# A change to a kernel

A Trainium2 kernel in raw Bass. Each change is traced through the code before it is run; then its result is given, and at the end why.

## The inputs

From the reference program:

~~~python
D_MODEL = 4096
BATCH = 1
SEQ = 256
DEPTH = 1
D_MIX = D_MODEL
W_CONV = D_MIX // 2
CONV_GROUPS = 16
CONV_K = 3
N_HEADS = 16
HEAD_DIM = (D_MIX - W_CONV) // N_HEADS
N_KV = 4
GQA = N_HEADS // N_KV
W_ATT = N_HEADS * HEAD_DIM
W_KV = N_KV * HEAD_DIM
L_CMP = 32
D_CMP = 16
L_SLC = 64
N_SEL = 16
N_LOCAL = 2
WIN = 512
Q_BLOCK = 128
SEL_Q_CHUNK = 32
N_BRANCH = 3
DEEPNORM_ALPHA = (2 * DEPTH) ** 0.25
DEEPNORM_BETA = (8 * DEPTH) ** -0.25
LN_EPS = 1e-5
NEG = -1e30
BIG = 1e9
SPLIT_SIZES = (W_CONV, W_CONV, W_CONV, W_CONV,
               W_ATT,
               W_KV, W_KV, W_KV, W_KV, W_KV, W_KV,
               W_ATT,
               N_HEADS * N_BRANCH)
N_IN = sum(SPLIT_SIZES)
kernel_name = "hymba_conv_nsa_deepnorm"
_drawn_inputs = setup_inputs
def setup_inputs(seed: int = 0) -> dict:
    key = jax.random.key(seed)
    ks = jax.random.split(key, 12)
    f32 = jnp.float32
    def nrm(k, shape, s):
        return jax.random.normal(k, shape, f32) * s
    return {
        "x": nrm(ks[0], (BATCH, SEQ, D_MODEL), 1.0),
        "w_in": nrm(ks[1], (DEPTH, D_MODEL, N_IN), D_MODEL ** -0.5),
        "conv_w": nrm(ks[2], (DEPTH, CONV_K, W_CONV), CONV_K ** -0.5),
        "cmp_pos_k": nrm(ks[3], (DEPTH, L_CMP, HEAD_DIM), 0.2),
        "cmp_w1_k": nrm(ks[4], (DEPTH, L_CMP * HEAD_DIM, HEAD_DIM), (L_CMP * HEAD_DIM) ** -0.5),
        "cmp_w2_k": nrm(ks[5], (DEPTH, HEAD_DIM, HEAD_DIM), HEAD_DIM ** -0.5),
        "cmp_pos_v": nrm(ks[6], (DEPTH, L_CMP, HEAD_DIM), 0.2),
        "cmp_w1_v": nrm(ks[7], (DEPTH, L_CMP * HEAD_DIM, HEAD_DIM), (L_CMP * HEAD_DIM) ** -0.5),
        "cmp_w2_v": nrm(ks[8], (DEPTH, HEAD_DIM, HEAD_DIM), HEAD_DIM ** -0.5),
        "w_out": nrm(ks[9], (DEPTH, D_MIX, D_MODEL), D_MIX ** -0.5 * DEEPNORM_BETA),
        "ln_g": 1.0 + nrm(ks[10], (DEPTH, D_MODEL), 0.02),
        "ln_b": nrm(ks[11], (DEPTH, D_MODEL), 0.02),
    }
def setup_inputs(seed=0):
    import zlib
    import numpy as np
    out = dict(_drawn_inputs(seed))
    spreads = {}
    factors = {'cmp_pos_k': 8.0,
     'cmp_w1_k': 5.151,
     'cmp_w2_k': 5.103,
     'cmp_pos_v': 5.001,
     'ln_g': 2.853,
     'ln_b': 2.87}
    for name, (base, spread) in spreads.items():
        noise = np.random.default_rng([zlib.crc32(name.encode()), seed]).standard_normal(out[name].shape)
        drawn = base * np.exp(spread * noise) if base else spread * noise
        out[name] = __import__('jax').numpy.asarray(drawn.astype(out[name].dtype))
    for name, factor in factors.items():
        out[name] = (out[name] * factor).astype(out[name].dtype)
    return out
~~~

## The kernel

This version passes the check below. Parts that the changes do not touch are left out, as marked.

~~~python
from contextlib import ExitStack
import numpy as np
import concourse.bass as bass
from concourse import mybir
F32 = mybir.dt.float32
F32R = mybir.dt.float32r
BF16 = mybir.dt.bfloat16
ALU = mybir.AluOpType
ACT = mybir.ActivationFunctionType
AX = mybir.AxisListType
P = 128
D = 4096
T = 256
TT = T // P
KT = D // P
W = 512
WC = 2048
HD = 128
NKV = 4
GQA = 4
WKV = NKV * HD
LC, DC = 32, 16
NC = T // DC - LC // DC + 1
SCALE = float(HD) ** -0.5
ALPHA = 2.0 ** 0.25
EPS = 1e-5
NEG = -1e30
C_H, C_BG, C_CG, C_ZC, C_Q = (WC * i for i in range(5))
C_KCMP = 5 * WC
C_VCMP = C_KCMP + WKV
C_KV = C_VCMP + WKV
C_ZA = C_KV + 4 * WKV
C_GATE = C_ZA + WC
NG = 48
GK = 2
GC = KT // GK
RING = 4
AHEAD = RING - 1
MLP_K = GC + 10
GATE0 = 2 * GC + 4
MLP_V = GATE0 + 3
PRO = GATE0 + 8
XP = GC
XA = 2
XS = 8
CH = 7
TURN = CH * GC
OUT0 = PRO + NKV * TURN
NOUT = D // W
LAST = OUT0 + NOUT * GC
assert TURN % RING == 0 and GC % RING == 0
ZA, KV, Q, H, CG, ZC, BG = range(CH)
PAIR = (1, 0, 1, 0, 1, 0, 2)
I_S, I_T, I_V, PERIOD = 57, 60, 65, 10
I_U = CH * GC - 15
TQ = 32
NQ = P // TQ
CP = 16
COLS = {ZA: C_ZA, Q: C_Q, H: C_H, CG: C_CG, ZC: C_ZC, BG: C_BG}
FIN = TT * NOUT
FIN_P = (1, 4, 6)
NP, NV = len(FIN_P), NOUT - len(FIN_P)
FB = 6
STORES = ((0, 2, 1, 3, 4, 5, 6, 7), (0, 2, 3, 1, 5, 4, 7, 6))
LOW = 32
RA = LOW + 2
def by_pool(i):
    return i % NOUT in FIN_P
def finished(i):
    return sum(1 for k in range(i + 1) if by_pool(k) == by_pool(i))
class Signal:
    def __init__(self, sem, per=0, before=0):
        self.sem, self.per, self.before = sem, per, before
    def at(self, g, k):
        return g * self.per + (self.before + k)
def chunk_done(g, c):
    return g * TURN + (PRO + GC * (c + 1))
def landed_at(n, g=0, per=TURN):
    first, twice = PRO + KV * GC, GC // RING
    if n >= OUT0:
        extra, again = NKV * twice, 0
    else:
        extra, again = min(max((n - first) // RING + 1, 0), twice), twice
    return g * (16 * (per // RING + again)) + 16 * (n // RING + 1 + extra)
def build(nc, x, w_in, conv_w, pos_k, w1_k, w2_k, pos_v, w1_v, w2_v, w_out, ln_g, ln_b, out):
# ... lines 86 to 88 left out
    with ExitStack() as ctx:
        top = [(nc.sbuf_base + 31) // 32 * 32]
        def region(kib):
            at = top[0]
            top[0] += int(kib * 1024)
            return at
        def place(name, shape, dt, at):
            return nc.alloc_sbuf_tensor_at(name, shape, dt, offset=at)
        def own(name, shape, dt):
            size = int(np.prod(shape[1:])) * (2 if dt == BF16 else 4)
            return place(name, shape, dt, region((size + 31) // 32 * 32 / 1024))
        r_x = region(64)
        xt_hi = place("xt_hi", [P, KT, T], F32R, r_x)
        xt_lo = place("xt_lo", [P, KT, T], F32R, r_x + 32 * 1024)
# ... lines 103 to 111 left out
        raw = [own(f"raw{i}", [P, GK * W], F32) for i in range(RING)]
        parts = [own(f"parts{i}", [P, 2, GK * W], F32R) for i in range(RING)]
        w_hi, w_lo = ([w[:, i, :] for w in parts] for i in range(2))
# ... lines 115 to 123 left out
        q_lo = place("q_lo", [P, GQA, T], F32R, r_q)
        q_hi = own("q_hi", [P, GQA, T], F32R)
        z_t = own("z_t", [P, GQA, T], F32)
        r_prob = top[0]
        prob = own("prob", [P, 2, 3, P], F32)
        p_t = own("p_t", [P, 2, 3, P], F32)
        pc_t = own("pc_t", [P, T], F32)
        conv = place("conv", [P, 4, T], F32, r_prob)
        att = own("att", [P, T], F32)
        ident = own("ident", [P, P], F32)
        causal = own("causal", [P, P], F32)
        c_neg = own("c_neg", [P, TT, NC], F32)
        c_ok = own("c_ok", [P, TT, NC], F32)
        taps = own("taps", [P, 3, 16], F32)
        taps_g = own("taps_g", [P, 3, 4], F32)
        gates = own("gates", [P, TT, NG], F32)
        gates_g = own("gates_g", [P, TT, GQA * 3], F32)
        kc = own("kc", [P, NKV, DC], F32)
        vc = own("vc", [P, NKV, HD], F32)
        vc_g = own("vc_g", [P, HD], F32)
        sc = own("sc", [P, TT, NC], F32)
        ec = own("ec", [P, TT, TQ], F32)
        c_max = own("c_max", [P, TT], F32)
        s_max = own("s_max", [P, TT, 2], F32)
        s_neg = own("s_neg", [P, TT, 2], F32)
        s_sum = own("s_sum", [P, TT, 3], F32)
# ... lines 150 to 170 left out
        bank = [ctx.enter_context(nc.psum_tensor(f"bank{i}", [P, W], F32)) for i in range(8)]
        def sem(name):
            return ctx.enter_context(nc.semaphore(name))
        landed = [sem(f"landed{i}") for i in range(RING)]
        s_hi = sem("s_hi")
        s_lo = sem("s_lo")
# ... lines 177 to 184 left out
        a_ps, a_h, a_l = sem("a_ps"), sem("a_h"), sem("a_l")
        a_pad = sem("a_pad")
        ec_0 = sem("ec_0")
        hid_4_in, hid_ps, hid_in = sem("hid_4_in"), sem("hid_ps"), sem("hid_in")
        gate_t_in, gates_ps, gates_in = sem("gate_t_in"), sem("gates_ps"), sem("gates_in")
        kc_ps, kc_in, vc_ps, vc_in = sem("kc_ps"), sem("kc_in"), sem("vc_ps"), sem("vc_in")
        group_in = Signal(sem("group_in"), 5)
        g_tok = Signal(sem("g_tok"), 2)
        g_in = Signal(sem("g_in"), 1)
        y_in = Signal(sem("y_in"), 2)
        y_hi = Signal(sem("y_hi"), 2)
        y_lo = Signal(sem("y_lo"), 2)
        za_tok = Signal(sem("za_tok"), 2)
# ... lines 198 to 205 left out
        mask_v = Signal(sem("mask_v"), 5 * GQA)
        mx_v = Signal(sem("mx_v"), 4 * GQA)
        neg_v = Signal(sem("neg_v"), 2 * GQA)
        exp_in = Signal(sem("exp_in"), GQA)
        rcp_v = Signal(sem("rcp_v"), 3 * GQA)
        p_in = Signal(sem("p_in"), 2 * GQA)
        pt_in = Signal(sem("pt_in"), GQA)
        o_ps = Signal(sem("o_ps"), GQA)
        o_in = Signal(sem("o_in"), GQA)
        o_hi = Signal(sem("o_hi"), GQA)
        o_lo = Signal(sem("o_lo"), GQA)
        h_tok = Signal(sem("h_tok"), 2)
        u_tok = Signal(sem("u_tok"), 2)
# ... lines 219 to 240 left out
        def as_f32(ap):
            return ap.bitcast(F32)
        def a_block(i, part, b):
            h, g0 = b // 2, b % 2 * 2
            src = bank[4 + b][:, :].rearrange("p (g t) -> p g t", g=2)
            return a_t[:, i, h, part, g0:g0 + 2, 0:T - h * DC], src[:, :, h * DC:T]
        def scores_of(t, b):
            if t == 0:
                at = b * (CP + P) + CP
                return bank[4][:, at:at + P]
            return bank[5][:, CP:CP + T] if b == 0 else bank[7][:, 0:T]
        @block.sync
        def _(sp):
            def load(slot, src, shape):
                k, c = shape
                dst = raw[slot][:, 0:k * c].rearrange("p (k c) -> p k c", k=k)
                sp.dma_start(dst, src).then_inc(landed[slot], 16)
            def rows(w, r0, n, c0, width):
                return w[bass.ds(r0, n * P), bass.ds(c0, width)].rearrange("(k p) c -> p k c", p=P)
# ... lines 260 to 272 left out
            def x_piece(q):
                cols = slice(q * D // XP, (q + 1) * D // XP)
                sp.dma_start(x_tok[:, :, cols], x[:, cols].rearrange("(t p) c -> p t c", p=P)
                             ).then_inc(x_in[q % XS], 16)
# ... lines 277 to 316 left out
        def _(pool):
# ... lines 318 to 338 left out
            for i in range(2):
                for part in range(2):
                    pool.memset(as_f32(a_t[:, i, 1, part, :, T - DC:T]), 0.0).then_inc(a_pad, 1)
            for half in range(2):
                pool.wait_ge(s_const, 4 + half)
                pool.affine_select(out=fold[:, :], in_=fold[:, :], compare_op=ALU.not_equal, fill=1.0,
                                   base=-half * (P // 2), pattern=[[-1, P // 2]], channel_multiplier=1
                                   ).then_inc(s_const, 1)
            pool.wait_ge(kc_in, 1)
            pool.wait_ge(vc_in, 1)
            pool.wait_ge(gates_in, 1)
            pool.wait_ge(taps_in, 1)
            with pool.Fori(0, NKV) as g:
                pool.wait_ge(cv.sem, cv.at(g, 0))
                for dst, src in ((keys[:, 0, 0:CP], kc[:, bass.ds(g, 1), :]),
                                 (keys[:, 1, 0:CP], kc[:, bass.ds(g, 1), :]),
                                 (vc_g[0:NC, :], vc[0:NC, bass.ds(g, 1), :])):
                    pool.tensor_copy(dst, src.rearrange("p a n -> p (a n)")).then_inc(group_in.sem, 1)
                pool.tensor_copy(taps_g[:, :, :], taps[:, :, bass.ds(g * 4, 4)]).then_inc(group_in.sem, 1)
                pool.tensor_copy(gates_g[:, :, :], gates[:, :, bass.ds(g * (3 * GQA), 3 * GQA)]
                                 ).then_inc(group_in.sem, 1)
            pool.wait_ge(s_used, OUT0)
            pool.dma_start(gamma[:, :], ln_g.to_broadcast([P, D])).then_inc(norm_in, 16)
            def residual(c0, b):
                pool.dma_start(x_res[b][:, :, :], x[:, bass.ds(c0, W)].rearrange("(t p) c -> p t c", p=P)
                               ).then_inc(res_in[b], 16)
            def times_gamma(c0, t):
                v = y[:, t, bass.ds(c0, W)]
                pool.tensor_tensor(v, v, gamma[:, bass.ds(c0, W)], ALU.mult).then_inc(y_gamma, 1)
            def affine_rows(half):
                cols = slice(half * D // 2, (half + 1) * D // 2)
                for row, n, src in ((0, 2, ln_g), (2, 1, ln_b), (LOW, 1, ln_g), (LOW + 1, 1, ln_b)):
                    pool.dma_start(affine_raw[row:row + n, :], src[:, cols].to_broadcast([n, D // 2])
                                   ).then_inc(affine_raw_in, 16)
# ... lines 373 to 395 left out
            for t in range(TT):
                pool.wait_ge(y_stat, 2 * NOUT - 1 + t)
                times_gamma((NOUT - 1) * W, t)
                for k in range(NP):
# ... lines 400 to 402 left out
                    v = y[:, t, FIN_P[k] * W:(FIN_P[k] + 1) * W]
                    pool.tensor_tensor(v, v, offset[:, k, :], ALU.add).then_inc(n_out_p, 1)
        @block.scalar
        def _(act):
            def split(n, g=0, per=TURN):
                s = n % RING
                act.wait_ge(landed[s], landed_at(n, g, per))
                if n >= RING:
                    act.wait_ge(s_used, g * per + (n - AHEAD))
                act.activation(w_hi[s][:, :], raw[s][:, :], ACT.Copy).then_inc(s_hi, 1)
            def x_high(q):
                act.wait_ge(xt_ps, q + 1)
                act.activation(xt_hi[:, GK * q:GK * (q + 1), :], bank[4 + q % 4][:, :].rearrange(
                    "p (k t) -> p k t", k=GK), ACT.Copy).then_inc(xt_h, 1)
            def a_high(i):
                for b in range(4):
                    act.wait_ge(a_ps, 4 * i + b + 1)
                    dst, src = a_block(i, 0, b)
                    act.activation(dst, src, ACT.Copy).then_inc(a_h, 1)
            for n in range(AHEAD):
                split(n)
                if n == 0:
                    x_high(0)
            for i in range(PRO):
# ... lines 427 to 436 left out
                split(i + AHEAD)
            act.wait_ge(s_used, PRO)
            act.activation(gate_t[:, :], bank[0][:, 0:T], ACT.Copy).then_inc(gate_t_in, 1)
            act.wait_ge(hid_ps, 2)
            act.activation(hid[:, 1].rearrange("p g n -> p (g n)"), bank[3][:, 0:64],
                           ACT.Silu).then_inc(hid_in, 1)
            act.wait_ge(gates_ps, 1)
            act.activation(gates[:, :, :], bank[1][:, 0:T].rearrange("p (t c) -> p t c", t=TT)[:, :, P - NG:P],
                           ACT.Sigmoid).then_inc(gates_in, 1)
            def evacuate(dst, func, c, g, done):
                act.wait_ge(s_used, chunk_done(g, c))
                for t in range(TT):
                    act.activation(dst[:, t, :], bank[2 * PAIR[c] + t][:, :], func
                                   ).then_inc(done.sem, 1)
            with act.Fori(0, NKV) as g:
                for i in range(TURN):
                    if i == 5:
                        for b in range(2):
                            act.wait_ge(y_in.sem, y_in.at(g, b + 1))
                            act.activation(mix_hi[:, bass.ds(g * 4 + (12 + 2 * b), 2), :],
                                           conv[:, 2 * b:2 * b + 2, :], ACT.Copy).then_inc(y_hi.sem, 1)
                    if i == GC * (ZA + 1):
                        act.wait_ge(cv.sem, cv.at(g, 0))
# ... lines 460 to 465 left out
                    for first, ready, src, dst, done in ((GC * (KV + 1) + 6, k_in, keys, keys_hi, k_hi),
                                                         (GC * (Q + 1) + 6, q_in, q_t, q_hi, q_h)):
                        if i == first:
                            act.wait_ge(ready.sem, ready.at(g, 1))
                            if src is keys:
                                act.wait_ge(group_in.sem, group_in.at(g, 5))
                            act.activation(dst[:, :, :], src[:, :, :], ACT.Copy).then_inc(done.sem, 1)
                    for r in range(GQA):
                        if i == I_S + PERIOD * r:
# ... lines 475 to 477 left out
                                for b in range(2):
                                    last = act.activation(
                                        prob[:, b, t:2 * t + 1, :].rearrange("p k c -> p (k c)"),
                                        scores_of(t, b), ACT.Exp, scale=SCALE, bias=s_neg[:, t, b:b + 1],
                                        accum_out=s_sum[:, t, b + 1:b + 2])
                            last.then_inc(exp_in.sem, 1)
                        if i == I_V + PERIOD * r:
                            act.wait_ge(o_in.sem, o_in.at(g, r + 1))
                            act.activation(mix_hi[:, bass.ds(g * 4 + r, 1), :].rearrange("p a t -> p (a t)"),
                                           att[:, :], ACT.Copy).then_inc(o_hi.sem, 1)
                    if i == GC * (H + 1):
                        act.wait_ge(q_in.sem, q_in.at(g, 1))
                        evacuate(tok_a, ACT.Copy, H, g, h_tok)
# ... lines 491 to 493 left out
            for i in range(GC):
                if i == 5:
                    for b in range(2):
                        act.wait_ge(y_in.sem, y_in.at(NKV, b + 1))
                        act.activation(mix_hi[:, KT - 4 + 2 * b:KT - 2 + 2 * b, :],
                                       conv[:, 2 * b:2 * b + 2, :], ACT.Copy).then_inc(y_hi.sem, 1)
                split(OUT0 + i + AHEAD)
            def affine_high(half):
                act.wait_ge(affine_raw_in, 64 * (half + 1))
                act.activation(affine[:, half * D // 2:(half + 1) * D // 2], affine_raw[:, :], ACT.Copy
                               ).then_inc(affine_hi, 1)
# ... lines 505 to 511 left out
            def deviation(t):
                act.wait_ge(mv_in, t + 1)
                act.activation(std[:, t:t + 1], mv[:, t, 1:2], ACT.Sqrt, bias=eps[:, :]).then_inc(std_in, 1)
            for t in range(TT):
                deviation(t)
                act.wait_ge(terms_ps, t + 1)
                act.activation(terms_t[:, t, :], bank[0][0:RA, 0:P], ACT.Copy).then_inc(terms_t_in, 1)
                for k in range(NP):
                    i = t * NOUT + FIN_P[k]
                    v = y[:, t, FIN_P[k] * W:(FIN_P[k] + 1) * W]
                    if k == 0:
                        act.wait_ge(y_gamma, 2 * NOUT - 2)
                        act.wait_ge(rstd_in, t + 1)
                    act.activation(v, v, ACT.Copy, scale=rstd[:, t:t + 1]).then_inc(scaled, 1)
                    act.wait_ge(offset_ps, i + 1)
                    if t:
                        act.wait_ge(n_out_p, (t - 1) * NP + k + 1)
                    act.activation(offset[:, k, :], bank[2 + i % FB][:, :], ACT.Copy
                                   ).then_inc(offset_in, 1)
        @block.vector
        def _(dve):
            def split(n, g=0, per=TURN, width=GK * W):
                s = n % RING
                dve.wait_ge(s_hi, g * per + (n + 1))
                dve.tensor_tensor(w_lo[s][:, 0:width], raw[s][:, 0:width], as_f32(w_hi[s][:, 0:width]),
                                  ALU.subtract).then_inc(s_lo, 1)
            def low(dst, src, high, done):
                dve.tensor_tensor(dst, src, as_f32(high), ALU.subtract).then_inc(done, 1)
            def x_low(q):
                dve.wait_ge(xt_h, q + 1)
                rows = slice(GK * q, GK * (q + 1))
                low(xt_lo[:, rows, :], bank[4 + q % 4][:, :].rearrange("p (k t) -> p k t", k=GK),
                    xt_hi[:, rows, :], xt_l)
            def a_low(i):
                for b in range(4):
                    dve.wait_ge(a_h, 4 * i + b + 1)
                    dst, src = a_block(i, 1, b)
                    low(dst, src, a_block(i, 0, b)[0], a_l)
            def a_tokens(i):
                for t in range(TT):
                    dve.wait_ge(s_used, (GC, GATE0)[i])
                    for h in range(2):
                        last = dve.tensor_tensor(
                            a_tok[:, i, h, t, :].rearrange("p (g d) -> p g d", g=NKV),
                            bank[2 * i + t][:, :].rearrange("p (g d) -> p g d", g=NKV),
                            pos_sb[:, i, h:h + 1, :].to_broadcast([P, NKV, HD]), ALU.add)
                        last.then_inc(a_in, 1)
            dve.memset(conv[:, :, :], 0.0).then_inc(cv.sem, 1)
            for t in range(TT):
                dve.memset(tok_b[:, t, :], 0.0).then_inc(zc_tok.sem, 1)
            dve.memset(ec[:, :, :], 0.0).then_inc(ec_0, 1)
            for n in range(AHEAD):
                split(n)
                if n == 0:
                    x_low(0)
            for i in range(PRO):
                if i < XP - 1:
                    x_low(i + 1)
# ... lines 570 to 589 left out
                    a_low(1)
                if i == MLP_V + 4:
                    dve.wait_ge(s_used, i)
                    dve.tensor_copy(hid_4[:, 1].rearrange("p l e -> p (l e)"), bank[2][:, 0:2 * HD]
                                    ).then_inc(hid_4_in, 1)
                split(i + AHEAD)
            dve.wait_ge(vc_ps, 1)
            dve.tensor_copy(vc[0:NC, :, :], bank[7][0:NC, :].rearrange("p (g d) -> p g d", g=NKV)
                            ).then_inc(vc_in, 1)
            def gate(g):
                dve.wait_ge(s_used, chunk_done(g, -1))
                dve.wait_ge(zc_tok.sem, zc_tok.at(g, 0))
                for t in range(TT):
                    dve.tensor_tensor(tok_b[:, t, :], bank[4 + t][:, :], tok_b[:, t, :], ALU.mult
                                      ).then_inc(g_tok.sem, 1)
            def quarter(a):
                return slice(TQ * a, TQ * (a + 1))
            def features(dst, src, a):
                for c in range(NQ):
                    last = dve.transpose(
                        dst[quarter(c)].rearrange("p f (t n) -> p t f n", t=TT)[:, :, :, quarter(a)],
                        src[quarter(a)][:, :, :, quarter(c)])
                return last
            def blocks_of(tok):
                return tok[:, :, :].rearrange("p t (f c) -> p t f c", c=P)
            def conv_gate(g, a):
                if a == 0:
                    dve.wait_ge(g_tok.sem, g_tok.at(g, 2))
                last = features(q_t, blocks_of(tok_b), a)
                if a == NQ - 1:
                    last.then_inc(g_in.sem, 1)
            def conv_out(g):
                dve.wait_ge(cv.sem, cv.at(g, 0))
                dve.wait_ge(g_in.sem, g_in.at(g, 1))
                for b in range(2):
                    v = conv[:, 2 * b:2 * b + 2, :]
                    dve.tensor_tensor(v, q_t[:, 2 * b:2 * b + 2, :], v, ALU.mult).then_inc(y_in.sem, 1)
            def conv_low(g, block0):
                for b in range(2):
                    dve.wait_ge(y_hi.sem, y_hi.at(g, b + 1))
                    at = bass.ds(block0 + 2 * b, 2)
                    low(mix_lo[:, at, :], conv[:, 2 * b:2 * b + 2, :], mix_hi[:, at, :], y_lo.sem)
            with dve.Fori(0, NKV) as g:
                for i in range(TURN):
# ... lines 634 to 658 left out
                    for r in range(GQA):
# ... lines 660 to 705 left out
                                last.then_inc(p_in.sem, 1)
                        a = i - (I_T + PERIOD * r)
                        if a == 0:
                            dve.wait_ge(ec_0, 1)
                            dve.wait_ge(p_in.sem, p_in.at(g, 2 * r + 2))
                        if 0 <= a < NQ:
                            dve.transpose(pc_t[0:TQ].rearrange("p (t n) -> p t n", t=TT)[:, :, quarter(a)],
                                          ec[quarter(a)])
                            for c in range(NQ):
                                last = dve.transpose(
                                    p_t[quarter(c)].rearrange("p b k n -> p (b k) n")[:, :, quarter(a)],
                                    prob[quarter(a)].rearrange("p b k n -> p (b k) n")[:, :, quarter(c)])
                        if a == NQ - 1:
                            last.then_inc(pt_in.sem, 1)
                        if i == I_V + PERIOD * r:
                            dve.wait_ge(o_ps.sem, o_ps.at(g, r + 1))
                            dve.wait_ge(z_in.sem, z_in.at(g, 1))
                            dve.tensor_tensor(att[:, :], bank[6][:, 0:T], z_t[:, r, :], ALU.mult
                                              ).then_inc(o_in.sem, 1)
                        if i == I_V + PERIOD * r + 1:
                            dve.wait_ge(o_hi.sem, o_hi.at(g, r + 1))
# ... lines 727 to 756 left out
            def tile_sums(c, b, t):
                dve.scalar_tensor_tensor(out=y[:, t, bass.ds(c * W, W)], in0=x_res[b][:, t, :],
                                         scalar=ALPHA, in1=bank[2 * (1 - b) + t][:, :],
                                         op0=ALU.mult, op1=ALU.add).then_inc(y_sum, 1)
            def tile_stats(c, t, sums):
                dve.wait_ge(y_sum, sums)
                st = stats[:, t, bass.ds(c, 1), :].rearrange("p a s -> p (a s)")
                dve.bn_stats(st, y[:, t, bass.ds(c * W, W)]).then_inc(y_stat, 1)
            def chunk_sums(c, b, loads, done, before):
                dve.wait_ge(s_used, done)
                dve.wait_ge(res_in[b], loads)
                for t in range(TT):
                    tile_sums(c, b, t)
                for t in range(TT):
                    tile_stats(c, t, before + (t + 1))
# ... lines 772 to 783 left out
            def affine_low(half):
                v = affine[LOW:RA, half * D // 2:(half + 1) * D // 2]
                dve.wait_ge(affine_hi, half + 1)
                low(v, affine_raw[LOW:RA, :], v, affine_lo)
# ... lines 788 to 799 left out
            def mean_var(t):
                tile_sums(NOUT - 1, 1, t)
                tile_stats(NOUT - 1, t, 4 + 2 * (NOUT - 1) + t + 1)
                dve.wait_ge(y_stat, 2 * NOUT - 1 + t)
                dve.bn_aggr(mv[:, t, :], stats[:, t, :, :].rearrange("p c s -> p (c s)")
                            ).then_inc(mv_in, 1)
            def scale_shift(t):
                dve.wait_ge(std_in, t + 1)
                dve.reciprocal(rstd[:, t:t + 1], std[:, t:t + 1]).then_inc(rstd_in, 1)
                dve.wait_ge(rstd_in, t + 1)
                for dst, n in ((shift[:, t:t + 1], 1), (terms[:, t, 0:RA:LOW].bitcast(F32R), 2)):
                    dve.scalar_tensor_tensor(out=dst, in0=mv[:, t, 0:1].to_broadcast([P, n]), scalar=-1.0,
                                             in1=rstd[:, t:t + 1].to_broadcast([P, n]),
                                             op0=ALU.mult, op1=ALU.mult).then_inc(shift_in, 1)
                dve.wait_ge(shift_in, 2 * t + 2)
                dve.tensor_tensor(terms[:, t, 1:2], shift[:, t:t + 1], terms[:, t, 0:1], ALU.subtract
                                  ).then_inc(terms_in, 1)
            def finish(i):
                t, c = divmod(i, NOUT)
                v = y[:, t, c * W:(c + 1) * W]
                dve.wait_ge(y_gamma, 2 * NOUT - 2 if c < NOUT - 1 else 2 * NOUT - 1 + t)
                dve.wait_ge(offset_ps, i + 1)
                dve.scalar_tensor_tensor(out=v, in0=v, scalar=rstd[:, t:t + 1], in1=bank[2 + i % FB][:, :],
                                         op0=ALU.mult, op1=ALU.add).then_inc(n_out_v, 1)
# ... lines 824 to 837 left out
        def _(pe):
            def granule(n, hi, lo, k0, pair, first, last, rows=range(GK), tokens=range(TT)):
                s = n % RING
                for k in rows:
                    wh, wl = w_hi[s][:, k * W:(k + 1) * W], w_lo[s][:, k * W:(k + 1) * W]
                    for t in tokens:
                        xh, xl = (m[:, k0 + k, t * P:(t + 1) * P] for m in (hi, lo))
                        acc = bank[2 * pair + t][:, :]
                        pe.matmul(acc, xh, wl, start=first and k == 0, stop=False)
                        pe.matmul(acc, xh, wh, start=False, stop=False)
                        mm = pe.matmul(acc, xl, wh, start=False, stop=last and k == GK - 1)
                return mm
            def transpose(dst, src):
                rows = src.shape[0]
                return pe.transpose(dst, src, ident[0:rows, 0:rows])
            def x_transposes(q):
                pe.wait_ge(x_in[q % XS], 16 * (q // XS + 1))
                if q >= 4:
                    pe.wait_ge(xt_l, q - 3)
                for k in range(GK):
                    for t in range(TT):
                        kt = GK * q + k
                        last = transpose(bank[4 + q % 4][:, k * T + t * P:k * T + (t + 1) * P],
                                         x_tok[:, t, kt * P:(kt + 1) * P])
                last.then_inc(xt_ps, 1)
# ... lines 863 to 876 left out
            def chunk_granules(base, g, per, hi, lo, pair, steps):
                for j in range(GC):
                    steps(j)
                    n = base + j
                    if base == GC and n >= MLP_K:
                        n += 4
                    pe.wait_ge(s_lo, g * per + (n + 1))
                    granule(n, hi, lo, GK * j, pair, j == 0, j == GC - 1).then_inc(s_used, 1)
            pe.wait_ge(s_const, 1)
            x_transposes(0)
            def chunk0_steps(j):
                if j < XP - 1:
                    x_transposes(j + 1)
                pe.wait_ge(xt_l, j + 1)
            def mlp(i, j, acc):
                n = (MLP_K, MLP_V)[i] + j
                pe.wait_ge(s_lo, n + 1)
                pe.wait_ge(a_l, 4 * i + 4)
                for k in range(8):
                    h, at = divmod(8 * j + k, DC)
                    tokens = a_t[:, i, h].rearrange("p l g t -> p l (g t)")[:, :, at:NKV * T:DC]
                    mm = pe.matmul(acc.rearrange("p (l e) -> p l e", l=2), tokens,
                                   parts[n % RING][:, :, k * HD:(k + 1) * HD],
                                   start=j == 0 and k == 0, stop=j == 3 and k == 7)
                mm.then_inc(s_used, 1)
            def sum_parts(i, acc):
                pe.wait_ge(hid_4_in, i + 1)
                pe.matmul(acc, hid_4[:, i, 0, :], fold[:, :], start=True, stop=False)
                pe.matmul(acc, hid_4[:, i, 1, :], fold[:, :], start=False, stop=True).then_inc(hid_ps, 1)
            def chunk1_steps(j):
                i = GC + j + (4 if j >= MLP_K - GC else 0)
# ... lines 908 to 920 left out
                if i == MLP_K + 8:
                    pe.wait_ge(hid_in, 1)
                    pe.matmul(bank[1][:, 384:448], w2_sb[:, 0, :], hid[:, 0].rearrange("p g n -> p (g n)"),
                              start=True, stop=True).then_inc(kc_ps, 1)
            def gate_granule(n):
                pe.wait_ge(s_lo, n + 1)
                j = n - GATE0 - (4 if n >= MLP_V else 0)
                for k in range(8):
                    wh, wl = (m[n % RING][:, k * P:(k + 1) * P] for m in (w_hi, w_lo))
                    xh, xl = (m[:, 8 * j + k, :] for m in (xt_hi, xt_lo))
                    acc = bank[0][:, 0:T]
                    pe.matmul(acc, wh, xl, start=j == 0 and k == 0, stop=False)
                    pe.matmul(acc, wh, xh, start=False, stop=False)
                    mm = pe.matmul(acc, wl, xh, start=False, stop=j == 3 and k == 7)
                mm.then_inc(s_used, 1)
            chunk_granules(0, 0, 0, xt_hi, xt_lo, 0, chunk0_steps)
            chunk_granules(GC, 0, 0, xt_hi, xt_lo, 1, chunk1_steps)
            gate_granule(GATE0)
            a_transposes(1)
            gate_granule(GATE0 + 1)
# ... lines 941 to 946 left out
            for t in range(TT):
                last = transpose(bank[1][:, t * P:(t + 1) * P], gate_t[:, t * P:(t + 1) * P])
            last.then_inc(gates_ps, 1)
            pe.wait_ge(hid_in, 2)
            for g in range(NKV):
                mm = pe.matmul(bank[7][0:NC, g * HD:(g + 1) * HD], hid[:, 1, g, 0:NC], w2_sb[:, 1, :],
                               start=True, stop=True)
            mm.then_inc(vc_ps, 1)
            def group_steps(g, i):
                if i == 0:
                    pe.wait_ge(cv.sem, cv.at(g, 0))
                if i == GC * KV:
                    pe.wait_ge(gates_in, 1)
                    pe.wait_ge(zc_tok.sem, zc_tok.at(g, 0))
                if i == GC * Q:
# ... lines 962 to 965 left out
                    pe.wait_ge(q_tok.sem, q_tok.at(g, 2))
                for r in range(GQA):
                    if i == I_S + PERIOD * r:
                        if r:
                            pe.wait_ge(exp_in.sem, exp_in.at(g, r))
                        else:
                            pe.wait_ge(g_tok.sem, g_tok.at(g, 2))
                            pe.wait_ge(k_lo.sem, k_lo.at(g, 1))
                            pe.wait_ge(q_l.sem, q_l.at(g, 1))
                        first = bank[4][:, 0:2 * (CP + P)].rearrange("p (b k) -> p b k", b=2)
                        for t, acc, at in ((0, first, (slice(0, 2), slice(0, CP + P))),
                                           (1, bank[5][:, 0:CP + T], (0, slice(0, CP + T))),
                                           (1, bank[7][:, 0:T], (1, slice(CP, CP + T)))):
# ... lines 979 to 981 left out
                            pe.matmul(acc, qh, kh, start=False, stop=False)
                            mm = pe.matmul(acc, ql, kh, start=False, stop=True)
                            if at[0] != 0:
                                mm.then_inc(s_ps.sem, 1)
                    if i == I_V + PERIOD * r:
                        pe.wait_ge(pt_in.sem, pt_in.at(g, r + 1))
                        if r:
                            pe.wait_ge(o_in.sem, o_in.at(g, r))
                        acc = bank[6][:, 0:T]
                        pe.matmul(acc, vc_g[0:NC, :], pc_t[0:NC, :], start=True, stop=False)
                        for b in range(2):
                            v = tok_b[:, :, (2 * b + 1) * P:(2 * b + 2) * P]
                            pe.matmul(acc, v[:, 0, :], p_t[:, b, 0:2, :].rearrange("p k n -> p (k n)"),
                                      start=False, stop=False)
                            mm = pe.matmul(acc[:, P:T], v[:, 1, :], p_t[:, b, 2, :], start=False, stop=b == 1)
                        mm.then_inc(o_ps.sem, 1)
                if i == GC * ZC:
                    pe.wait_ge(h_tok.sem, h_tok.at(g, 2))
                if i == GC * BG:
                    pe.wait_ge(exp_in.sem, exp_in.at(g, GQA))
            pe.wait_ge(vc_in, 1)
            with pe.Fori(0, NKV) as g:
                for c in range(CH):
                    chunk_granules(PRO + c * GC, g, TURN, xt_hi, xt_lo, PAIR[c],
                                   lambda j, c=c: group_steps(g, c * GC + j))
            def first_steps(j):
                if j == 0:
                    pe.wait_ge(cv.sem, cv.at(NKV, 0))
                if j == 14:
                    pe.wait_ge(y_lo.sem, y_lo.at(NKV, 2))
            def second_steps(j):
                if j == 0:
                    pe.wait_ge(zc_tok.sem, zc_tok.at(NKV, 0))
            def no_steps(j):
                pass
# ... lines 1017 to 1029 left out
            def last_granule(j, rows, t):
                return granule(LAST - GC + j, mix_hi, mix_lo, GK * j, 0, False, j == GC - 1, rows, (t,))
            def terms_transpose(t):
                pe.wait_ge(terms_in, t + 1)
                if t:
                    pe.wait_ge(terms_t_in, t)
                transpose(bank[0][0:RA, 0:P], terms[:, t, :]).then_inc(terms_ps, 1)
            def offsets(blocks):
                for i in blocks:
                    t, c = divmod(i, NOUT)
                    if i >= FB:
                        if by_pool(i - FB):
                            pe.wait_ge(offset_in, finished(i - FB))
                        else:
                            pe.wait_ge(n_out_v, finished(i - FB))
                    pe.matmul(bank[2 + i % FB][:, :], terms_t[:, t, :], affine[:, c * W:(c + 1) * W],
                              start=True, stop=True).then_inc(offset_ps, 1)
# ... lines 1047 to 1067 left out
NAMES = ["x", "w_in", "conv_w", "cmp_pos_k", "cmp_w1_k", "cmp_w2_k", "cmp_pos_v", "cmp_w1_v",
         "cmp_w2_v", "w_out", "ln_g", "ln_b"]
def kernel(**inputs):
# ... lines 1071 to 1074 left out
    for name in NAMES:
        a = np.ascontiguousarray(inputs[name])
        arrays[f"in_{name}"] = a
        args.append(nc.dram_tensor(f"in_{name}", a.shape, mybir.dt.from_np(a.dtype),
                                   kind="ExternalInput").ap())
    o = nc.dram_tensor("out_y", (1, T, D), F32, kind="ExternalOutput").ap()
# ... lines 1081 to 1083 left out
~~~

## The check

Each version is built for the chip and then run in the instruction-level simulator with its race detector on. The run must end, and the outputs must be finite and agree with the reference within bounds. A version can fail by a data race, a semaphore race, a deadlock, NaN or inf, wrong values, a read of memory that it has not written, or a refusal by the build. The simulator fills memory that was never written with NaN and refuses most reads of bytes that still belong to an earlier tile.

## Change 1, to the kernel above

~~~diff
--- before.py
+++ after.py
@@ -32,6 +32,7 @@
 C_ZA = C_KV + 4 * WKV
 C_GATE = C_ZA + WC
 NG = 48
+GW = P // 2
 GK = 2
 GC = KT // GK
 RING = 4
@@ -51,7 +52,7 @@
 assert TURN % RING == 0 and GC % RING == 0
 ZA, KV, Q, H, CG, ZC, BG = range(CH)
 PAIR = (1, 0, 1, 0, 1, 0, 2)
-I_S, I_T, I_V, PERIOD = 57, 60, 65, 10
+I_S, I_T, I_V, PERIOD = 57, 60, 66, 10
 I_U = CH * GC - 15
 TQ = 32
 NQ = P // TQ
@@ -68,6 +69,8 @@
     return i % NOUT in FIN_P
 def finished(i):
     return sum(1 for k in range(i + 1) if by_pool(k) == by_pool(i))
+def is_gate(n):
+    return GATE0 <= n < MLP_V or MLP_V + 4 <= n < PRO
 class Signal:
     def __init__(self, sem, per=0, before=0):
         self.sem, self.per, self.before = sem, per, before
@@ -127,7 +130,8 @@
         r_prob = top[0]
         prob = own("prob", [P, 2, 3, P], F32)
         p_t = own("p_t", [P, 2, 3, P], F32)
-        pc_t = own("pc_t", [P, T], F32)
+        pc_s = own("pc_s", [P, T], F32R)
+        pc_t = place("pc_t", [P, T], F32, top[0] - T * 4)
         conv = place("conv", [P, 4, T], F32, r_prob)
         att = own("att", [P, T], F32)
         ident = own("ident", [P, P], F32)
@@ -139,8 +143,8 @@
         gates = own("gates", [P, TT, NG], F32)
         gates_g = own("gates_g", [P, TT, GQA * 3], F32)
         kc = own("kc", [P, NKV, DC], F32)
-        vc = own("vc", [P, NKV, HD], F32)
-        vc_g = own("vc_g", [P, HD], F32)
+        vc = own("vc", [P, NKV, HD], F32R)
+        vc_g = own("vc_g", [P, HD], F32R)
         sc = own("sc", [P, TT, NC], F32)
         ec = own("ec", [P, TT, TQ], F32)
         c_max = own("c_max", [P, TT], F32)
@@ -188,6 +192,8 @@
         hid_4_in, hid_ps, hid_in = sem("hid_4_in"), sem("hid_ps"), sem("hid_in")
         gate_t_in, gates_ps, gates_in = sem("gate_t_in"), sem("gates_ps"), sem("gates_in")
         kc_ps, kc_in, vc_ps, vc_in = sem("kc_ps"), sem("kc_in"), sem("vc_ps"), sem("vc_in")
+        vc_0, vc_h = sem("vc_0"), sem("vc_h")
+        gate_sum_1, gate_sum = sem("gate_sum_1"), sem("gate_sum")
         group_in = Signal(sem("group_in"), 5)
         g_tok = Signal(sem("g_tok"), 2)
         g_in = Signal(sem("g_in"), 1)
@@ -209,6 +215,7 @@
         exp_in = Signal(sem("exp_in"), GQA)
         rcp_v = Signal(sem("rcp_v"), 3 * GQA)
         p_in = Signal(sem("p_in"), 2 * GQA)
+        pc_h, pc_l = Signal(sem("pc_h"), 2 * GQA), Signal(sem("pc_l"), GQA)
         pt_in = Signal(sem("pt_in"), GQA)
         o_ps = Signal(sem("o_ps"), GQA)
         o_in = Signal(sem("o_in"), GQA)
@@ -346,13 +353,14 @@
                                    ).then_inc(s_const, 1)
             pool.wait_ge(kc_in, 1)
             pool.wait_ge(vc_in, 1)
+            pool.wait_ge(vc_h, 2)
             pool.wait_ge(gates_in, 1)
             pool.wait_ge(taps_in, 1)
             with pool.Fori(0, NKV) as g:
                 pool.wait_ge(cv.sem, cv.at(g, 0))
                 for dst, src in ((keys[:, 0, 0:CP], kc[:, bass.ds(g, 1), :]),
                                  (keys[:, 1, 0:CP], kc[:, bass.ds(g, 1), :]),
-                                 (vc_g[0:NC, :], vc[0:NC, bass.ds(g, 1), :])):
+                                 (vc_g[0:3 * TQ, :], vc[0:3 * TQ, bass.ds(g, 1), :])):
                     pool.tensor_copy(dst, src.rearrange("p a n -> p (a n)")).then_inc(group_in.sem, 1)
                 pool.tensor_copy(taps_g[:, :, :], taps[:, :, bass.ds(g * 4, 4)]).then_inc(group_in.sem, 1)
                 pool.tensor_copy(gates_g[:, :, :], gates[:, :, bass.ds(g * (3 * GQA), 3 * GQA)]
@@ -409,7 +417,11 @@
                 act.wait_ge(landed[s], landed_at(n, g, per))
                 if n >= RING:
                     act.wait_ge(s_used, g * per + (n - AHEAD))
-                act.activation(w_hi[s][:, :], raw[s][:, :], ACT.Copy).then_inc(s_hi, 1)
+                if is_gate(n):
+                    dst, src = (m[s][:, :].rearrange("p (k c) -> p k c", c=P) for m in (w_hi, raw))
+                    act.activation(dst[:, :, 0:GW], src[:, :, P - GW:P], ACT.Copy).then_inc(s_hi, 1)
+                else:
+                    act.activation(w_hi[s][:, :], raw[s][:, :], ACT.Copy).then_inc(s_hi, 1)
             def x_high(q):
                 act.wait_ge(xt_ps, q + 1)
                 act.activation(xt_hi[:, GK * q:GK * (q + 1), :], bank[4 + q % 4][:, :].rearrange(
@@ -440,9 +452,13 @@
             act.wait_ge(hid_ps, 2)
             act.activation(hid[:, 1].rearrange("p g n -> p (g n)"), bank[3][:, 0:64],
                            ACT.Silu).then_inc(hid_in, 1)
-            act.wait_ge(gates_ps, 1)
-            act.activation(gates[:, :, :], bank[1][:, 0:T].rearrange("p (t c) -> p t c", t=TT)[:, :, P - NG:P],
-                           ACT.Sigmoid).then_inc(gates_in, 1)
+            act.wait_ge(gate_sum, 1)
+            act.activation(gates[:, :, :], gates[:, :, :], ACT.Sigmoid).then_inc(gates_in, 1)
+            act.wait_ge(vc_ps, 1)
+            act.wait_ge(vc_0, 1)
+            for row in (0, 2 * TQ):
+                act.activation(vc[row:row + NC, :, :], bank[7][0:NC, :].rearrange("p (g d) -> p g d", g=NKV),
+                               ACT.Copy).then_inc(vc_h, 1)
             def evacuate(dst, func, c, g, done):
                 act.wait_ge(s_used, chunk_done(g, c))
                 for t in range(TT):
@@ -481,6 +497,11 @@
                                         scores_of(t, b), ACT.Exp, scale=SCALE, bias=s_neg[:, t, b:b + 1],
                                         accum_out=s_sum[:, t, b + 1:b + 2])
                             last.then_inc(exp_in.sem, 1)
+                        if i == I_T + PERIOD * r + NQ:
+                            act.wait_ge(pt_in.sem, pt_in.at(g, r + 1))
+                            for row in (0, TQ):
+                                act.activation(pc_s[row:row + TQ, :], pc_t[2 * TQ:3 * TQ, :], ACT.Copy
+                                               ).then_inc(pc_h.sem, 1)
                         if i == I_V + PERIOD * r:
                             act.wait_ge(o_in.sem, o_in.at(g, r + 1))
                             act.activation(mix_hi[:, bass.ds(g * 4 + r, 1), :].rearrange("p a t -> p (a t)"),
@@ -530,13 +551,17 @@
                                    ).then_inc(offset_in, 1)
         @block.vector
         def _(dve):
+            def low(dst, src, high, done):
+                dve.tensor_tensor(dst, src, as_f32(high), ALU.subtract).then_inc(done, 1)
             def split(n, g=0, per=TURN, width=GK * W):
                 s = n % RING
                 dve.wait_ge(s_hi, g * per + (n + 1))
+                if is_gate(n):
+                    dst, src = (m[s][:, :].rearrange("p (k c) -> p k c", c=P) for m in (w_hi, raw))
+                    low(dst[:, :, GW:P], src[:, :, P - GW:P], dst[:, :, 0:GW], s_lo)
+                    return
                 dve.tensor_tensor(w_lo[s][:, 0:width], raw[s][:, 0:width], as_f32(w_hi[s][:, 0:width]),
                                   ALU.subtract).then_inc(s_lo, 1)
-            def low(dst, src, high, done):
-                dve.tensor_tensor(dst, src, as_f32(high), ALU.subtract).then_inc(done, 1)
             def x_low(q):
                 dve.wait_ge(xt_h, q + 1)
                 rows = slice(GK * q, GK * (q + 1))
@@ -560,6 +585,7 @@
             for t in range(TT):
                 dve.memset(tok_b[:, t, :], 0.0).then_inc(zc_tok.sem, 1)
             dve.memset(ec[:, :, :], 0.0).then_inc(ec_0, 1)
+            dve.memset(as_f32(vc[:, :, :]), 0.0).then_inc(vc_0, 1)
             for n in range(AHEAD):
                 split(n)
                 if n == 0:
@@ -593,9 +619,15 @@
                     dve.tensor_copy(hid_4[:, 1].rearrange("p l e -> p (l e)"), bank[2][:, 0:2 * HD]
                                     ).then_inc(hid_4_in, 1)
                 split(i + AHEAD)
-            dve.wait_ge(vc_ps, 1)
-            dve.tensor_copy(vc[0:NC, :, :], bank[7][0:NC, :].rearrange("p (g d) -> p g d", g=NKV)
-                            ).then_inc(vc_in, 1)
+            dve.wait_ge(gates_ps, 1)
+            logits = bank[1][:, 0:T].rearrange("p (t c) -> p t c", t=TT)
+            dve.tensor_copy(gates[:, :, :], logits[:, :, GW - NG:GW]).then_inc(gate_sum_1, 1)
+            dve.wait_ge(gate_sum_1, 1)
+            dve.tensor_tensor(gates[:, :, :], logits[:, :, P - NG:P], gates[:, :, :], ALU.add
+                              ).then_inc(gate_sum, 1)
+            dve.wait_ge(vc_h, 2)
+            src = bank[7][0:NC, :].rearrange("p (g d) -> p g d", g=NKV)
+            low(vc[TQ:TQ + NC, :, :], src, vc[0:NC, :, :], vc_in)
             def gate(g):
                 dve.wait_ge(s_used, chunk_done(g, -1))
                 dve.wait_ge(zc_tok.sem, zc_tok.at(g, 0))
@@ -709,7 +741,7 @@
                             dve.wait_ge(ec_0, 1)
                             dve.wait_ge(p_in.sem, p_in.at(g, 2 * r + 2))
                         if 0 <= a < NQ:
-                            dve.transpose(pc_t[0:TQ].rearrange("p (t n) -> p t n", t=TT)[:, :, quarter(a)],
+                            dve.transpose(pc_t[2 * TQ:3 * TQ].rearrange("p (t n) -> p t n", t=TT)[:, :, quarter(a)],
                                           ec[quarter(a)])
                             for c in range(NQ):
                                 last = dve.transpose(
@@ -717,6 +749,10 @@
                                     prob[quarter(a)].rearrange("p b k n -> p (b k) n")[:, :, quarter(c)])
                         if a == NQ - 1:
                             last.then_inc(pt_in.sem, 1)
+                        if i == I_T + PERIOD * r + NQ:
+                            rows = slice(2 * TQ, 3 * TQ)
+                            dve.wait_ge(pc_h.sem, pc_h.at(g, 2 * r + 2))
+                            low(pc_s[rows, :], pc_t[rows, :], pc_s[0:TQ, :], pc_l.sem)
                         if i == I_V + PERIOD * r:
                             dve.wait_ge(o_ps.sem, o_ps.at(g, r + 1))
                             dve.wait_ge(z_in.sem, z_in.at(g, 1))
@@ -926,12 +962,10 @@
                 pe.wait_ge(s_lo, n + 1)
                 j = n - GATE0 - (4 if n >= MLP_V else 0)
                 for k in range(8):
-                    wh, wl = (m[n % RING][:, k * P:(k + 1) * P] for m in (w_hi, w_lo))
-                    xh, xl = (m[:, 8 * j + k, :] for m in (xt_hi, xt_lo))
-                    acc = bank[0][:, 0:T]
-                    pe.matmul(acc, wh, xl, start=j == 0 and k == 0, stop=False)
-                    pe.matmul(acc, wh, xh, start=False, stop=False)
-                    mm = pe.matmul(acc, wl, xh, start=False, stop=j == 3 and k == 7)
+                    for m in (xt_lo, xt_hi):
+                        mm = pe.matmul(bank[0][:, 0:T], w_hi[n % RING][:, k * P:(k + 1) * P], m[:, 8 * j + k, :],
+                                       start=j == 0 and k == 0 and m is xt_lo,
+                                       stop=j == 3 and k == 7 and m is xt_hi)
                 mm.then_inc(s_used, 1)
             chunk_granules(0, 0, 0, xt_hi, xt_lo, 0, chunk0_steps)
             chunk_granules(GC, 0, 0, xt_hi, xt_lo, 1, chunk1_steps)
@@ -969,6 +1003,8 @@
                         if r:
                             pe.wait_ge(exp_in.sem, exp_in.at(g, r))
                         else:
+                            pe.wait_ge(vc_in, 1)
+                            pe.wait_ge(vc_h, 2)
                             pe.wait_ge(g_tok.sem, g_tok.at(g, 2))
                             pe.wait_ge(k_lo.sem, k_lo.at(g, 1))
                             pe.wait_ge(q_l.sem, q_l.at(g, 1))
@@ -985,10 +1021,11 @@
                                 mm.then_inc(s_ps.sem, 1)
                     if i == I_V + PERIOD * r:
                         pe.wait_ge(pt_in.sem, pt_in.at(g, r + 1))
+                        pe.wait_ge(pc_l.sem, pc_l.at(g, r + 1))
                         if r:
                             pe.wait_ge(o_in.sem, o_in.at(g, r))
                         acc = bank[6][:, 0:T]
-                        pe.matmul(acc, vc_g[0:NC, :], pc_t[0:NC, :], start=True, stop=False)
+                        pe.matmul(acc, vc_g[0:3 * TQ, :], pc_s[0:3 * TQ, :], start=True, stop=False)
                         for b in range(2):
                             v = tok_b[:, :, (2 * b + 1) * P:(2 * b + 2) * P]
                             pe.matmul(acc, v[:, 0, :], p_t[:, b, 0:2, :].rearrange("p k n -> p (k n)"),
@@ -999,7 +1036,6 @@
                     pe.wait_ge(h_tok.sem, h_tok.at(g, 2))
                 if i == GC * BG:
                     pe.wait_ge(exp_in.sem, exp_in.at(g, GQA))
-            pe.wait_ge(vc_in, 1)
             with pe.Fori(0, NKV) as g:
                 for c in range(CH):
                     chunk_granules(PRO + c * GC, g, TURN, xt_hi, xt_lo, PAIR[c],
~~~

### Trace

1. The hunks in order.
- Constants: `GW = 64`, `I_V` 65→66, and `is_gate(n)`.
- Buffers: `pc_s` is [128,256] F32R, and `pc_t` is F32 at the same bytes (`top[0] - T * 4`). `vc` and `vc_g` become F32R.
- Semaphores: `vc_0`, `vc_h`, `gate_sum_1`, `gate_sum`, `pc_h` (8 per group), `pc_l` (4 per group).
- Pool: waits `vc_h` 2 and copies 96 rows of `vc` into `vc_g`.
- Scalar: gate granules fill only columns 0:64 of each 128 in `w_hi`. Sigmoid runs in place on `gates`. Two copies of bank 7 go to `vc` rows 0 and 64. Two copies of `pc_t` rows 64:96 go to `pc_s` rows 0 and 32.
- Vector: `low` moves up; gate low parts go to columns 64:128 of `w_hi`; `vc` is zeroed; the gate logits are summed; `vc` rows 32:47 are written; the `ec` transpose goes to rows 64:96; a new subtract writes `pc_s` rows 64:96.
- Tensor: two gate matmuls per k; new waits; K=96 for the compressed values; the `vc_in` wait before the loop moves to I_S.

2. Is `is_gate` aligned with what the tensor engine consumes? GC=16, MLP_K=26, GATE0=36, MLP_V=39, PRO=44. The gates are n=36, 37, 38 and 43, giving j=0, 1, 2, 3. The MLP granules 26..29 and 39..42 are excluded, and n≥44 in the loops is never a gate. The sets match.

3. Do the packed columns carry the right gates? The source is columns 64:128, and the 48 gates are at 80:128. High parts land at 16:64, which is `GW - NG:GW`; low parts land at 80:128, which is `P - NG:P`. The two matmuls give (wh and wl) times (xl and xh), and adding the two column ranges gives the full product. The start flag is set only at j=0, k=0 with `xt_lo`. Values agree.

4. Is the slot written in time and in order? The vector `split` waits `s_hi` ≥ n+1 before writing `w_hi` columns 64:128, and the tensor engine waits `s_lo` ≥ n+1. The next scalar write of that slot, n+4, waits `s_used` ≥ n+1. Ordered.

5. Gate sum. `gates_ps` 1 precedes the copy from bank 1. The add waits `gate_sum_1`, with one PSUM input and one SBUF input. Sigmoid waits `gate_sum`. The KV chunk writes banks 0 and 1 only after `pe.wait_ge(gates_in, 1)`, so bank 1 is safe.

6. Bank 7 and the moved `vc_in` wait. Scalar reads bank 7 twice after `vc_ps`; vector reads it after `vc_h` 2. No overlap. The first ZA chunk uses banks 2 and 3, KV 0 and 1, Q 2 and 3. The first printed write to bank 7 is the score matmul at i=57, r=0, now behind `vc_in` and `vc_h`. The left-out lines in `group_steps` cannot be judged. Closed by the printed waits.

7. Who writes the 96 rows of `vc`? The memset covers all of them (`vc_0`). Scalar writes 0..14 and 64..78 after waiting for it, and vector writes 32..46. The rest stays zero. Pool waits both semaphores; the tensor engine reaches `vc_g` through `k_lo`, behind `k_hi`, behind `group_in.at(g, 5)`. The `vc` subtract reads bank 7 rows 0:15 and `vc[0:NC]`, so it has only one SBUF input.

8. The `pc` values. For r=0, a=0..3 (i=60..63), transposes write `pc_t` rows 64:96 and the last raises `pt_in`. At i=64 scalar waits `pt_in` and writes `pc_s` rows 0:32 and 32:64, raising `pc_h` to 2. Vector waits `2 * r + 2` = 2 and subtracts. The tensor engine at i=66 waits `pt_in` 1 and `pc_l` 1. For r=3 `pc_h` needs 8 in group 0, and group 1 starts from 8. Counts fit. Rows 15..31 of the transposed block come from `ec` columns zeroed under `ec_0`. The sum over rows is vh·ph + vl·ph + vh·pl, which is what is wanted.

9. Reuse across r. The transposes of r=1 start at i=70, after vector waited `o_ps` for r=0 at i=66. Scalar's next copies wait `pt_in` 2, which follows it. The alias of `pc_t` and `pc_s` is therefore ordered, since scalar writes rows 0:64 only and vector rewrites 64:96 in place.

10. Operand legality of each new vector instruction. The gate `low` has both SBUF inputs on partition 0. The `pc` one is `low(pc_s[rows, :], pc_t[rows, :], pc_s[0:TQ, :], pc_l.sem)` with `rows = slice(2 * TQ, 3 * TQ)`. `low` emits `dve.tensor_tensor(dst, src, as_f32(high), ALU.subtract)`. Input 0 is SBUF starting at partition 64, and input 1 is SBUF starting at partition 0. The Trainium skill's "VectorE: DVE Perf Modes" page states that the compiler back end compares the start partitions of the SBUF inputs of a `tensor_tensor` and refuses the instruction (NCC_IBIR297) when they differ. Here they are 64 and 0, quadrants 2 and 0. Neither input is in PSUM, and `as_f32` changes only the dtype.

11. Could some line make the starts equal? `place("pc_t", ...)` shares the byte offset within a partition, not the partition. Scalar stores high copies at 0 and 32 only, and neither row block starts at 64. The unchanged `affine_low` reads `affine_raw[LOW:RA]` with `affine[LOW:RA]`, both from partition 32, so it meets the rule where this line does not. Nothing closes the question.

12. Remaining points. The last `I_V` is 96 and its follow-up is 97, inside the 112-step turn; `I_U` is also 97, whose lines are left out. Space grows only slightly, since `pc_t` is aliased and `vc` keeps its size.

13. Weighing. Dataflow, counts and values hold in the printed lines. The one fault is static and independent of schedule: a subtract with SBUF inputs at partitions 64 and 0, met when the kernel is built. The forecast is a refusal by the build, before any simulated value matters.

Verdict before the run: the build refuses it (chance of passing: 6 in 100).

### Result

The version passed the check.

## Why change 1 passed

A near version failed with a data race:

~~~text
PsumBankConflict: PSUM bank conflict (core 0): DVE READ(bank7) and the earlier Activation READ(bank7) both use PSUM bank 7, partitions 0-31, and nothing orders them: the earlier instruction is Activation instruction #77 and engine DVE is only synchronized with Activation instructions through #76.
Prior Instruction I-1298 : ACT Activation out=[dt.float32r@vc_91_set+32768:[[512, 15], [1, 512]]] in=[dt.float32@bank7_set:[[512, 15], [1, 512]], 0, 1, 0] func=ActivationFunctionType.Copy  update:S[vc_h]++1
[cut]
~~~

From that version to this one:

~~~diff
--- before.py
+++ after.py
@@ -626,5 +626,5 @@
             dve.tensor_tensor(gates[:, :, :], logits[:, :, P - NG:P], gates[:, :, :], ALU.add
                               ).then_inc(gate_sum, 1)
-            dve.wait_ge(vc_h, 1)
+            dve.wait_ge(vc_h, 2)
             src = bank[7][0:NC, :].rearrange("p (g d) -> p g d", g=NKV)
             low(vc[TQ:TQ + NC, :, :], src, vc[0:NC, :, :], vc_in)
~~~

The place where the near version broke was bank 7, which two engines now read in the evacuation of `vc`. `for row in (0, 2 * TQ):` makes the scalar engine read `bank[7][0:NC, :]` twice, each copy adding 1 to `vc_h`. The vector engine then reads the same bank in `low(vc[TQ:TQ + NC, :, :], src, vc[0:NC, :, :], vc_in)`. Its data needs only the first copy, since it reads `vc[0:NC]`. Its access to the bank must follow both.

`dve.wait_ge(vc_h, 2)` gives that order. The near version waited for 1. The message reports DVE READ(bank7) against Activation instruction #77, with DVE synchronized only through #76. The printed output offset is 32768, which is 64 rows of 512 elements, so #77 is the second copy, with `row` = 64.

The rule comes from the message and from the Trainium skill's PSUM page: two engines may not use one bank and 32-partition quadrant at once, reads against reads included. On a chip the page gives a `PSUM_COLLISION` error and mostly wrong data for colliding readers; not run.

The later score matmul that overwrites bank 7 stands behind `pe.wait_ge(vc_in, 1)` and `pe.wait_ge(vc_h, 2)`.

The trace in hindsight. Steps 10 and 13 went wrong, and step 11, whose readings of the start partitions are true, carried the same assumption. Step 10 read the starts correctly: `low(pc_s[rows, :], pc_t[rows, :], pc_s[0:TQ, :], pc_l.sem)` has SBUF inputs at partitions 64 and 0. It then assumed that the check's build applies the NCC_IBIR297 refusal which the skill's VectorE page gives for the compiler back end. The passing version contains this line, so this build did not apply that refusal. No printed line showed beforehand which verifier runs.

The same page's hang model was never applied. The instruction is an A by that model and leaves R for SBUF at quadrant 2. A later `split` has both SBUF inputs in quadrant 0, so it is held, which ends the exposure; by the model the pair does not hang. That is not run, and the simulator pass does not settle it.

Step 6 reached the right line, but "No overlap" gave no reason why the threshold must be 2 when the operand needs only the first copy.

Step 12 was also wrong that space grows slightly: `pc_s` takes the 1024 bytes per partition that `pc_t` had, `pc_t` is placed on the same bytes, and `vc` and `vc_g` keep their sizes, so the printed SBUF allocations do not grow.

To carry over. When an evacuation of a PSUM bank is split into several reads of one 32-partition quadrant on one engine, check that another engine's later access to that bank and quadrant waits for the last of them, even if its data needs only the first.
